# A change to a kernel

A Trainium2 kernel in raw Bass. Each change is traced through the code before it is run; then its result is given, and at the end why.

## The inputs

From the reference program:

~~~python
D_MODEL = 2048
BATCH = 1
SEQ = 256
DEPTH = 2
N_A = DEPTH // 2
N_B = DEPTH - N_A
CHUNK = 128
D_A = D_MODEL
G_A = 16
GD_A = D_A // G_A
N_HEADS = 16
HEAD_DIM = 128
D_B = N_HEADS * HEAD_DIM
BLOCK_Q = 128
D_FF = 5632
CONV_W = 3
EPS = 1e-6
kernel_name = "yoco_gmlp_stickbreaking_hybrid"
_drawn_inputs = setup_inputs
def setup_inputs(seed: int = 0) -> dict:
    key = jax.random.key(seed)
    ks = jax.random.split(key, 24)
    f32 = jnp.float32
    def nrm(k, shape, scale):
        return jax.random.normal(k, shape, f32) * scale
    def gain(k, shape):
        return 1.0 + 0.02 * jax.random.normal(k, shape, f32)
    return {
        "x": jax.random.normal(ks[0], (BATCH, SEQ, D_MODEL), f32),
        "pre_mix_g": gain(ks[1], (DEPTH, D_MODEL)),
        "post_mix_g": gain(ks[2], (DEPTH, D_MODEL)),
        "pre_ffn_g": gain(ks[3], (DEPTH, D_MODEL)),
        "post_ffn_g": gain(ks[4], (DEPTH, D_MODEL)),
        "a_w_in": nrm(ks[5], (N_A, D_MODEL, 2 * D_A), D_MODEL ** -0.5),
        "a_v_norm_g": gain(ks[6], (N_A, D_A)),
        "a_w_spatial": nrm(ks[7], (N_A, G_A, CHUNK, CHUNK), CHUNK ** -0.5),
        "a_b_spatial": gain(ks[8], (N_A, G_A, CHUNK)),
        "a_w_out": nrm(ks[9], (N_A, D_A, D_MODEL), D_A ** -0.5),
        "kv_norm_g": gain(ks[10], (D_MODEL,)),
        "w_k": nrm(ks[11], (D_MODEL, D_B), D_MODEL ** -0.5),
        "w_v": nrm(ks[12], (D_MODEL, D_B), D_MODEL ** -0.5),
        "b_w_q": nrm(ks[13], (N_B, D_MODEL, D_B), D_MODEL ** -0.5),
        "b_w_o": nrm(ks[14], (N_B, D_B, D_MODEL), D_B ** -0.5),
        "ffn_w_up": nrm(ks[15], (DEPTH, D_MODEL, 2 * D_FF), D_MODEL ** -0.5),
        "ffn_conv_w": nrm(ks[16], (DEPTH, CONV_W, 2 * D_FF), CONV_W ** -0.5),
        "ffn_conv_b": nrm(ks[17], (DEPTH, 2 * D_FF), 0.02),
        "ffn_w_down": nrm(ks[18], (DEPTH, D_FF, D_MODEL), D_FF ** -0.5),
    }
def setup_inputs(seed=0):
    import zlib
    import numpy as np
    out = dict(_drawn_inputs(seed))
    spreads = {}
    factors = {'post_ffn_g': 3.572, 'a_v_norm_g': 16.501, 'a_b_spatial': 11.111, 'kv_norm_g': 86.701}
    for name, (base, spread) in spreads.items():
        noise = np.random.default_rng([zlib.crc32(name.encode()), seed]).standard_normal(out[name].shape)
        drawn = base * np.exp(spread * noise) if base else spread * noise
        out[name] = __import__('jax').numpy.asarray(drawn.astype(out[name].dtype))
    for name, factor in factors.items():
        out[name] = (out[name] * factor).astype(out[name].dtype)
    return out
~~~

## The kernel

This version passes the check below. Parts that the changes do not touch are left out, as marked.

~~~python
from contextlib import ExitStack
import concourse.bass as bass
from concourse import mybir
ALU = mybir.AluOpType
ACT = mybir.ActivationFunctionType
AX = mybir.AxisListType
F32 = mybir.dt.float32
F32R = mybir.dt.float32r
P = 128
BLK = 512
UK = 2
RING = 4
EPS = 1e-6
HI, LO = 0, 1
# ... lines 15 to 17 left out
        self.w, self.starts, self.step, self.pairs = w, starts, step, pairs
        self.units = w.shape[0] // (UK * P)
        self.first = before.end if before else 0
        self.block0 = before.block_end if before else 0
        self.end = self.first + 2 * pairs * self.units
        self.block_end = self.block0 + 2 * pairs
    def column(self, i, h):
        return self.starts[h] + i * self.step
    def unit(self, b):
        return self.first + b * self.units
def build_trunk(nc, x, pre_mix_g, post_mix_g, pre_ffn_g, post_ffn_g, a_w_in, a_v_norm_g, a_w_spatial,
                a_b_spatial, a_w_out, kv_norm_g, w_k, w_v, b_w_q, b_w_o, ffn_w_up, ffn_conv_w,
                ffn_conv_b, ffn_w_down, out):
    _, T, D = x.shape
    NH = T // P
    KT = D // P
    G = a_w_spatial.shape[1]
    FF = ffn_w_down.shape[1]
    FT = FF // P
    HEADS = w_k.shape[1] // P
    NB = D // BLK
    TB = BLK // P
    FP = FF // BLK
    TAPS = ffn_conv_w.shape[1]
    PAD = TAPS - 1
    ATT = T + P
    STEPS = HEADS // 2
    LAST = NB - 1
    SCALE = float(P) ** -0.5
    assert T == 2 * P and G == KT and HEADS == KT and a_w_spatial.shape[2] == P
    gate_v = Phase(None, a_w_in[0], (D, D + BLK), 2 * BLK, NB // 2)
    gate_u = Phase(gate_v, a_w_in[0], (0, BLK), 2 * BLK, NB // 2)
    a_out = Phase(gate_u, a_w_out[0], (0, BLK), 2 * BLK, NB // 2)
# ... lines 51 to 54 left out
    v_in = Phase(k_in, w_v, (0, BLK), 2 * BLK, NB // 2)
    b_out = Phase(v_in, b_w_o[0], (0, BLK), 2 * BLK, NB // 2)
# ... lines 57 to 60 left out
    NORMED = (a_out, down0, b_out, down1)
# ... lines 62 to 67 left out
    def place(name, shape, dtype, start):
        return nc.alloc_sbuf_tensor_at(name, [shape[0], *shape[1:]], dtype, offset=start)
# ... lines 70 to 74 left out
    KB = 1024
# ... lines 76 to 80 left out
    x_parts = place("x_parts", [P, KT, 2, T], F32R, x_at)
    post_gain = place("post_gain", [P, D], F32, x_at)
    mixed = place("mixed", [P, NB, NH, BLK], F32, x_at + 16 * KB)
    att = place("att", [P, HEADS, ATT], F32, x_at)
    log_beta = place("log_beta", [P, 2, ATT], F32, x_at + 24 * KB)
    att_exp = place("att_exp", [P, 2, ATT], F32, x_at + 27 * KB)
    arena = region(FT * 2 * T * 4)
    u_t = place("u_t", [P, KT, T], F32, arena)
    v_nat = place("v_nat", [P, NH, G, P], F32, arena + 16 * KB)
    mix_parts = place("mix_parts", [P, KT, 2, T], F32R, arena + 32 * KB)
    ws_t = place("ws_t", [P, G, P], F32, arena + 64 * KB)
    v_gain = place("v_gain", [P, D], F32, arena + 72 * KB)
    bias_row = place("bias_row", [1, G, P], F32, arena + 72 * KB)
    v_square = place("v_square", [P, G, P], F32, arena + 80 * KB)
    ws_nat = place("ws_nat", [P, G, P], F32, arena + 32 * KB)
    gain_rows = place("gain_rows", [P, P], F32, arena + 40 * KB)
    conv_rows = place("conv_rows", [P, 2 * (TAPS + 1), P], F32, arena + 41 * KB)
    g_parts = place("g_parts", [P, FT, 2, T], F32R, arena)
    val = place("val", [P, NH, D], F32, arena)
# ... lines 100 to 106 stand in the diff
    conv = place("conv", [P, TB, T], F32, conv_at)
    v_sum = place("v_sum", [P, NH, G], F32, conv_at + KB)
# ... lines 109 to 116 left out
    ident = sb("ident", [P, P])
    later = sb("later", [P, P])
    ones = sb("ones", [P, P])
    row_scale = sb("row_scale", [P, T])
    mask = sb("mask", [P, ATT])
    NGAIN = 6 * KT
    gains = sb("gains", [P, NGAIN])
    conv_cols = sb("conv_cols", [P, 2, TAPS + 1, 2 * FT])
# ... lines 125 to 136 left out
    with ExitStack() as ctx:
        ps = ctx.enter_context(nc.psum_tensor("ps", [P, 8, BLK], F32))
# ... lines 139 to 154 stand in the diff
        unit_split = sem("unit_split")
        unit_used = sem("unit_used")
        evacuated = sem("evacuated")
# ... lines 158 to 177 left out
        x_turned = sem("x_turned")
        x_hi_ready = sem("x_hi_ready")
        x_ready = sem("x_ready")
# ... lines 181 to 187 left out
        att_dve = sem("att_dve")
        summed = sem("summed")
        weighted = sem("weighted")
        o_hi_ready = sem("o_hi_ready")
# ... lines 192 to 209 stand in the diff
            def load_pair(ph, i, fresh=False):
                for hb in range(2):
                    for u in range(ph.units):
                        k = hb * ph.units + u
                        if not (fresh and k < RING):
                            sp.wait_ge(unit_split, i * (2 * ph.units) + (ph.first + k - RING + 1))
# ... lines 216 to 232 left out
        def _(pool):
# ... lines 234 to 245 left out
            def rsqrt(to, of, n, ready, done, count):
                pool.wait_ge(ready, count)
                pool.tensor_tensor(to, of, half_neg[:, 0:n], ALU.pow).then_inc(done, 1)
            def pre_rsqrt(t):
                rsqrt(pre_scale[:, :], pre_mean[:, :], NH, pre_meaned, pre_scaled, t + 1)
# ... lines 251 to 261 stand in the diff
                pool.wait_ge(v_step, 7 + half)
                if half == 0:
                    pool.wait_ge(v_gain_loaded, 16)
                vh = v_nat[:, half, :, :].rearrange("p g d -> p (g d)")
                pool.tensor_tensor(vh, vh, v_gain[:, :], ALU.mult).then_inc(v_normed, 1)
# ... lines 267 to 280 left out
        def _(act):
            def units(base, a, b):
                for k in range(a, b):
                    slot = k % RING
                    if isinstance(base, int):
                        act.wait_ge(raw_loaded[slot], 16 * ((base + k) // RING + 1))
                    else:
                        act.wait_ge(raw_loaded[slot], base_loads[0] + 16 * (k // RING + 1))
                    if not isinstance(base, int) or base + k >= RING:
                        act.wait_ge(unit_used, base + (k - RING + 1))
                    act.copy(w_hi[:, slot, :, :], raw[:, slot, :, :]).then_inc(unit_hi, 1)
            base_loads = [None]
            def copy_low(ph, block_no, low_no, used, bank, scale=None):
                act.wait_ge(unit_used, used)
                act.wait_ge(evacuated, block_no)
                src = ps[:, bank:bank + TB, T:2 * T]
                ins = act.copy(low[:, :, :], src) if scale is None else act.mul(low[:, :, :], src, scale)
# ... lines 298 to 304 stand in the diff
                    if half == 0:
                        act.wait_ge(half_done, NB * s + b + 1)
                    else:
                        act.wait_ge(unit_used, ph.unit(b + 1))
                    act.activation(junk[:, half, :], ps[:, bank + half, :], ACT.Square,
                                   accum_out=block_sq[:, half, b:b + 1]).then_inc(squared, 1)
            def square_stream(t, c):
                if t:
                    act.wait_ge(h_new, NH * (NB * (t - 1) + c + 1))
                    act.wait_ge(squared, NH * NB * t)
                if t + c:
                    act.wait_ge(pre_squared, NB * t + c)
                for half in range(NH):
                    if t == 0:
                        act.wait_ge(x_loaded[half], 16)
                    last = act.activation(junk[:, half, :], h[:, half, c * BLK:(c + 1) * BLK], ACT.Square,
                                          accum_out=stream_sq[:, half, c:c + 1])
# ... lines 322 to 328 stand in the diff
                        ins = act.activation(to[:, k, HI, :], turned(k), ACT.Copy, scale=gains[:, c:c + 1])
# ... lines 330 to 360 stand in the diff
                                          scale=pre_scale[:, half:half + 1])
                last.then_inc(evacuated, 1)
# ... lines 363 to 366 left out
            U = gate_v.units
# ... lines 368 to 385 left out
            def group_high(g2):
                act.wait_ge(group_gated, g2 + 1)
# ... lines 388 to 399 stand in the diff
                group_high(g2)
            for b in range(1, NB):
                units(a_out.unit(b), 0, RING)
# ... lines 403 to 409 stand in the diff
                act.wait_ge(conv_step, 3 * ff_block + 3)
                if not isinstance(j, int) or j:
# ... lines 412 to 457 left out
            for ph in (q_in, k_in):
                for b in range(NB):
# ... lines 460 to 462 left out
                    done, bank = ph.block0 + b - 1, column_bank((b + 1) % 2)
                    scaled = (ph is q_in) or b == 0
                    copy_low(ph, done, None, ph.unit(b), bank, SCALE if scaled else None)
# ... lines 466 to 472 stand in the diff
                last.then_inc(evacuated, 1)
            def att_softplus_1(j):
                act.wait_ge(scored, j + 1)
                if j:
                    act.wait_ge(att_dve, 5 * (j - 1) + 3)
# ... lines 478 to 482 left out
                act.activation(att_log[:, :, :], att_log[:, :, :], ACT.Ln, bias=1.0).then_inc(att_act, 1)
# ... lines 484 to 513 stand in the diff
                units(b_out.unit(b), RING, U)
# ... lines 515 to 518 left out
        def _(dve):
            def units(base, a, b):
                for k in range(a, b):
                    slot = k % RING
                    dve.wait_ge(unit_hi, base + (k + 1))
                    dve.tensor_tensor(w_lo[:, slot, :, :], raw[:, slot, :, :], w_hi[:, slot, :, :].bitcast(F32),
                                      ALU.subtract).then_inc(unit_split, 1)
# ... lines 526 to 530 left out
            def add_low(to, low_no, bank, scale=None):
                dve.wait_ge(low_copied, low_no)
                src = ps[:, bank:bank + TB, 0:T]
                if scale is None:
                    dve.tensor_tensor(to, src, low[:, :, :], ALU.add).then_inc(evacuated, 1)
                else:
                    dve.scalar_tensor_tensor(out=to, in0=src, scalar=scale, in1=low[:, :, :],
                                             op0=ALU.mult, op1=ALU.add).then_inc(evacuated, 1)
            def scale_tokens(to, block_no, low_no):
                dve.wait_ge(evacuated, block_no + 1)
                dve.tensor_tensor(to, to, row_scale[:, :].unsqueeze(1).to_broadcast([P, TB, T]), ALU.mult
# ... lines 542 to 548 stand in the diff
                                             post_gain[:, b * BLK:(b + 1) * BLK], ALU.mult)
                last.then_inc(evacuated, 1)
            def post_norm(s):
                for half in range(NH):
                    dve.wait_ge(squared, NH * (NB * s + LAST) + half + 1)
# ... lines 554 to 557 left out
            def update_stream(s, c):
                for half in range(NH):
                    if c == 0:
                        dve.wait_ge(post_scaled, NH * s + half + 1)
                        dve.wait_ge(evacuated, NORMED[s].block_end)
                    hc = h[:, half, c * BLK:(c + 1) * BLK]
                    dve.scalar_tensor_tensor(out=hc, in0=mixed[:, c, half, :],
                                             scalar=post_scale[:, half:half + 1], in1=hc,
                                             op0=ALU.mult, op1=ALU.add).then_inc(h_new, 1)
# ... lines 567 to 571 left out
            def pre_diagonals(t):
                dve.wait_ge(pre_scaled, t + 1)
                for half in range(NH):
# ... lines 575 to 589 stand in the diff
                dve.wait_ge(row_spread, t + 1)
# ... lines 591 to 597 stand in the diff
                        ins = dve.scalar_tensor_tensor(out=to[:, k, LO, :], in0=turned(k), scalar=gains[:, c:c + 1],
                                                       in1=to[:, k, HI, :].bitcast(F32),
# ... lines 600 to 618 stand in the diff
                dve.tensor_tensor(v_square[:, :, :], v_nat[:, half, :, :], v_nat[:, half, :, :], ALU.mult
# ... lines 620 to 627 left out
            def norm_v(half):
                dve.wait_ge(v_step, 6)
# ... lines 630 to 639 stand in the diff
            sum_v(0)
            units(gate_u.unit(0), RING + 1, RING + 2)
# ... lines 642 to 658 left out
            def gate_place(g2):
                return v_square[:, :, :].rearrange("p g d -> p (g d)")[:, (g2 % 4) * 2 * T:(g2 % 4 + 1) * 2 * T]
# ... lines 661 to 667 stand in the diff
                dve.wait_ge(group_hi, g2 + 1)
                dve.tensor_tensor(mix_parts[:, 2 * g2:2 * g2 + 2, LO, :],
# ... lines 670 to 692 stand in the diff
                for m in range(TB):
                    tile = i * TB + (part * FT + m)
                    w = conv_cols[:, layer, tap, bass.ds(tile, 1)]
                    src = conv_in[:, m, tap:tap + T]
# ... lines 697 to 727 left out
                                      ).then_inc(g_ready, 1)
# ... lines 729 to 737 stand in the diff
                    units(base, 0, RING)
# ... lines 739 to 755 left out
            for ph in (q_in, k_in):
# ... lines 757 to 766 stand in the diff
                    add_low(to_block, low_no, column_bank((b + 1) % 2), SCALE if to is q_t else None)
# ... lines 768 to 780 left out
            def att_exponent(j):
                dve.wait_ge(summed, j + 1)
                dve.wait_ge(att_dve, 5 * j + 3)
                dve.tensor_tensor(att_exp[:, :, :], log_beta[:, :, :], ps[:, 6:8, 0:ATT], ALU.subtract
                                  ).then_inc(att_dve, 1)
# ... lines 786 to 811 stand in the diff
                units(b_out.unit(b), RING, U)
# ... lines 813 to 815 left out
            for c in range(NB):
# ... lines 817 to 822 stand in the diff
                    for u in range(ph.units):
                        k = hb * ph.units + u
                        slot = k % RING
                        pe.wait_ge(unit_split, i * (2 * ph.units) + (ph.first + k + 1))
                        pe.wait_ge(ready, first_ready + UK * u + UK)
# ... lines 828 to 843 left out
            def tokens_out_unit(ph, i, hb, u, src, bank):
                k = hb * ph.units + u
                slot = k % RING
                for half in range(NH):
                    t0 = half * P
                    for kk in range(UK):
                        kt = UK * u + kk
                        first, last = kt == 0, kt == UK * ph.units - 1
                        to = ps[:, bank + half, :]
                        pe.matmul(to, src[:, kt, HI, t0:t0 + P], w_hi[:, slot, kk, :], start=first, stop=False)
                        pe.matmul(to, src[:, kt, HI, t0:t0 + P], w_lo[:, slot, kk, :], start=False, stop=False)
                        mm = pe.matmul(to, src[:, kt, LO, t0:t0 + P], w_hi[:, slot, kk, :], start=False, stop=last)
                    if half == 0 and last and ph in NORMED:
                        mm.then_inc(half_done, 1)
# ... lines 858 to 871 stand in the diff
                        if t:
                            pe.wait_ge(h_new, NH * (NB * (t - 1) + k // TB + 1))
# ... lines 874 to 929 stand in the diff
            with pe.Fori(0, a_out.pairs) as i:
# ... lines 931 to 937 stand in the diff
                with pe.Fori(0, DOWN[layer].pairs) as i:
# ... lines 939 to 945 stand in the diff
                with pe.Fori(0, k_in.pairs) as i:
                    columns_out(k_in, i, kv_parts, x_ready, KT * 2)
                def score(j):
                    pe.wait_ge(combined, NB + 2 * FP + 2 * NB)
                    if j:
                        pe.wait_ge(att_dve, 5 * (j - 1) + 3)
                    for a in range(2):
                        hd = 2 * j + a
                        pe.matmul(ps[:, 4 + a, 0:T], k_t[:, hd, 0:P], q_t[:, hd, :], start=True, stop=True)
                        mm = pe.matmul(ps[:, 4 + a, T:ATT], k_t[:, hd, P:T], q_t[:, hd, P:T], start=True, stop=True)
                    mm.then_inc(scored, 1)
                def sum_later(j):
                    pe.wait_ge(att_dve, 5 * j + 2)
                    if j:
                        pe.wait_ge(att_dve, 5 * (j - 1) + 4)
                    for a in range(2):
                        pe.matmul(ps[:, 6 + a, 0:ATT], later[:, :], att_sp[:, a, :], start=True, stop=False,
                                  skip_group_check=True)
# ... lines 964 to 992 stand in the diff
        'ffn_conv_b', 'ffn_w_down']
# ... lines 994 to 1007 left out
~~~

## The check

Each version is built for the chip and then run in the instruction-level simulator with its race detector on. The run must end, and the outputs must be finite and agree with the reference within bounds. A version can fail by a data race, a semaphore race, a deadlock, NaN or inf, wrong values, a read of memory that it has not written, or a refusal by the build. The simulator fills memory that was never written with NaN and refuses most reads of bytes that still belong to an earlier tile.

## Change 1, to the kernel above

~~~diff
--- before.py
+++ after.py
@@ -100,7 +100,7 @@
     q_t = place("q_t", [P, HEADS, T], F32, arena + 16 * KB)
     k_t = place("k_t", [P, HEADS, T], F32, arena + 32 * KB)
     kv_parts = place("kv_parts", [P, KT, 2, T], F32R, arena + 48 * KB)
-    o_parts = place("o_parts", [P, KT, 2, T], F32R, arena + 48 * KB)
+    o_parts = place("o_parts", [P, KT, 2, T], F32R, arena + 16 * KB)
     low = sb("low", [P, TB, T])
     conv_in = sb("conv_in", [P, TB, PAD + T])
     conv_at = region(TB * T * 4)
@@ -139,16 +139,19 @@
         def sem(name):
             return ctx.enter_context(nc.semaphore(name))
         x_loaded = [sem(f"x_loaded{i}") for i in range(NH)]
-        rows_loaded = sem("rows_loaded")
+        gains_loaded = sem("gains_loaded")
+        taps_loaded = sem("taps_loaded")
         spatial_loaded = sem("spatial_loaded")
         v_gain_loaded = sem("v_gain_loaded")
         bias_loaded = sem("bias_loaded")
         post_gain_loaded = sem("post_gain_loaded")
         constants = sem("constants")
         spatial_masked = sem("spatial_masked")
-        rows_turned = sem("rows_turned")
+        gains_turned = sem("gains_turned")
+        taps_turned = sem("taps_turned")
         spatial_turned = sem("spatial_turned")
-        columns_ready = sem("columns_ready")
+        gains_ready = sem("gains_ready")
+        taps_ready = sem("taps_ready")
         ws_ready = sem("ws_ready")
         raw_loaded = [sem(f"raw_loaded{i}") for i in range(RING)]
         unit_hi = sem("unit_hi")
@@ -192,18 +195,23 @@
         o_ready = sem("o_ready")
         dve_order = sem("dve_order")
         stored = sem("stored")
-        def token_bank(h_):
-            return 2 * h_
+        def token_bank(ph, h_):
+            return 2 * h_ + (4 if ph is a_out else 0)
+        def mixing_bank(g2):
+            return (g2 + 4) % 8
         def column_bank(h_, flip=0):
             return 4 * ((h_ + flip) % 2)
         def turned(k):
-            if k < 8:
-                return ps[:, k, 0:T]
-            return ps[:, 4 + (k - 8) // 2, (k % 2) * T:(k % 2 + 1) * T]
-        def att_slot(n):
-            part = {1: "scores", 2: "softplus", 0: "weights"}.get(n % 4)
-            j = (n - RING - {"scores": 1, "softplus": 2, "weights": 4}.get(part, 0)) // 4
-            return (part, j) if part and 0 <= j < STEPS else (None, None)
+            return ps[:, 4 + k % 4, 0:T]
+        SCORES, SUMS, EXP_LOG, SOFTPLUS, WEIGHTS = 2, 6, 7, 8, 10
+        V_UNITS = NB * v_in.units
+        WEIGHTED = [29, 29, 29, 29, 31, 31, 34, 34]
+        OUT_SLOT = [33, 33, 34, 34, 35, 35, 38, 38]
+        def weighted_bank(j):
+            return 4 + j % 4
+        def step_at(n, offset):
+            j = (n - offset) // 3
+            return j if (n - offset) % 3 == 0 and 0 <= j < STEPS else None
         block = ctx.enter_context(nc.Block())
         @block.sync
         def _(sp):
@@ -251,11 +259,18 @@
             def load_post_gain(s):
                 pool.dma_start(post_gain[:, :], POST_GAIN[s].unsqueeze(0).to_broadcast([P, D])
                                ).then_inc(post_gain_loaded, 16)
+            pool.dma_start(ws_nat[:, :, :], a_w_spatial[0].rearrange("g t s -> t g s")).then_inc(spatial_loaded, 16)
+            for layer in range(2):
+                row = layer * (TAPS + 1)
+                pool.dma_start(conv_rows[0:2 * FT, row:row + TAPS, :], ffn_conv_w[layer].rearrange("t (f p) -> f t p", p=P)
+                               ).then_inc(taps_loaded, 16)
+                pool.dma_start(conv_rows[0:2 * FT, row + TAPS, :], ffn_conv_b[layer].rearrange("(f p) -> f p", p=P)
+                               ).then_inc(taps_loaded, 16)
+            pool.dma_start(v_gain[:, :], a_v_norm_g[0:1, :].to_broadcast([P, D])).then_inc(v_gain_loaded, 16)
             pre_rsqrt(0)
             pool.wait_ge(spatial_loaded, 16)
             pool.affine_select(out=ws_nat[:, :, :], in_=ws_nat[:, :, :], compare_op=ALU.is_ge, fill=0.0,
                                base=0, pattern=[[0, G], [-1, P]], channel_multiplier=1).then_inc(spatial_masked, 1)
-            pool.dma_start(v_gain[:, :], a_v_norm_g[0:1, :].to_broadcast([P, D])).then_inc(v_gain_loaded, 16)
             rsqrt(v_scale[:, :, :].rearrange("p a g -> p (a g)"), v_mean[:, :, :].rearrange("p a g -> p (a g)"),
                   NH * G, v_step, v_step, 5)
             for half in range(NH):
@@ -298,7 +313,7 @@
                 ins.then_inc(low_copied, 1)
             def square(s, b):
                 ph = NORMED[s]
-                bank = token_bank(b % 2)
+                bank = token_bank(ph, b % 2)
                 if s + b:
                     act.wait_ge(squared, NH * (NB * s + b))
                 for half in range(NH):
@@ -322,7 +337,7 @@
                 last.then_inc(pre_squared, 1)
             def x_high(t, tiles):
                 for k in tiles:
-                    act.wait_ge(x_turned, KT * t + (k + 1 if k < 8 else k // 2 * 2 + 2))
+                    act.wait_ge(x_turned, KT * t + k + 1)
                     for name in PRE_GAIN[t]:
                         to = kv_parts if name == "kv" else x_parts
                         c = GAIN_AT[name] + k
@@ -330,31 +345,28 @@
                     ins.then_inc(x_hi_ready, 1)
             for row, g in ((0, pre_mix_g), (2 * KT, pre_ffn_g)):
                 act.dma_start(gain_rows[row:row + 2 * KT, :], g.rearrange("l (k p) -> (l k) p", p=P)
-                              ).then_inc(rows_loaded, 16)
-            act.dma_start(gain_rows[4 * KT:5 * KT, :], kv_norm_g.rearrange("(k p) -> k p", p=P)).then_inc(rows_loaded, 16)
+                              ).then_inc(gains_loaded, 16)
+            act.dma_start(gain_rows[4 * KT:5 * KT, :], kv_norm_g.rearrange("(k p) -> k p", p=P)).then_inc(gains_loaded, 16)
             act.dma_start(gain_rows[5 * KT:6 * KT, :], a_v_norm_g[0].rearrange("(k p) -> k p", p=P)
-                          ).then_inc(rows_loaded, 16)
-            for layer in range(2):
-                r = layer * (TAPS + 1)
-                act.dma_start(conv_rows[0:2 * FT, r:r + TAPS, :], ffn_conv_w[layer].rearrange("t (f p) -> f t p", p=P)
-                              ).then_inc(rows_loaded, 16)
-                act.dma_start(conv_rows[0:2 * FT, r + TAPS, :], ffn_conv_b[layer].rearrange("(f p) -> f p", p=P)
-                              ).then_inc(rows_loaded, 16)
-            act.dma_start(ws_nat[:, :, :], a_w_spatial[0].rearrange("g t s -> t g s")).then_inc(spatial_loaded, 16)
+                          ).then_inc(gains_loaded, 16)
             def turn_and_split(t, ph):
-                for c in range(NB - 1):
+                x_high(t, range(0, TB))
+                square_stream(t, 0)
+                units(ph.first, RING - 1, RING)
+                for c in (1, 2):
                     x_high(t, range(c * TB, (c + 1) * TB))
                     square_stream(t, c)
                 square_stream(t, NB - 1)
                 units(ph.first, RING, RING + 2)
                 x_high(t, range((NB - 1) * TB, KT))
                 units(ph.first, RING + 2, ph.units)
-            units(0, 0, RING)
+            units(0, 0, RING - 1)
+            act.wait_ge(gains_ready, 1)
             turn_and_split(0, gate_v)
             def gelu_v(b):
                 act.wait_ge(unit_used, gate_v.unit(b + 1))
                 act.wait_ge(pre_scaled, 1)
-                bank = token_bank(b % 2)
+                bank = token_bank(gate_v, b % 2)
                 for half in range(NH):
                     last = act.activation(v_nat[:, half, b * TB:(b + 1) * TB, :].rearrange("p g d -> p (g d)"),
                                           ps[:, bank + half, :], ACT.Gelu_apprx_tanh,
@@ -388,12 +400,13 @@
                 act.copy(mix_parts[:, 2 * g2:2 * g2 + 2, HI, :], v_square[:, :, :].rearrange(
                     "p g d -> p (g d)")[:, (g2 % 4) * 2 * T:(g2 % 4 + 1) * 2 * T].rearrange("p (g t) -> p g t", g=2)
                          ).then_inc(group_hi, 1)
-            units(a_out.first, 0, RING)
+            units(a_out.first, 0, RING - 1)
             copy_low(gate_u, gate_u.block_end - 1, NB, gate_u.end, column_bank(LAST % 2, 1))
-            for g2 in range(3):
+            for g2 in range(2):
                 group_high(g2)
+            units(a_out.first, RING - 1, RING)
             gelu_u(LAST)
-            for g2 in range(3, 4):
+            for g2 in range(2, 4):
                 group_high(g2)
             for g2 in range(4, 8):
                 units(a_out.first, g2, g2 + 1)
@@ -403,7 +416,7 @@
                 square(0, b - 1)
                 units(a_out.unit(b), RING, U)
             def after_normed(s, nxt):
-                units(nxt.first, 0, RING)
+                units(nxt.first, 0, RING - 1)
                 square(s, LAST)
                 turn_and_split(s + 1, nxt)
             def ffn_gate_silu(ff_block, j):
@@ -466,7 +479,7 @@
                     units(ph.unit(b), RING, U)
             def copy_value(b):
                 act.wait_ge(unit_used, v_in.unit(b + 1))
-                bank = token_bank(b % 2)
+                bank = token_bank(v_in, b % 2)
                 for half in range(NH):
                     last = act.activation(val[:, half, b * BLK:(b + 1) * BLK], ps[:, bank + half, :], ACT.Copy,
                                           scale=pre_scale[:, half:half + 1])
@@ -484,30 +497,29 @@
             def att_weight(j):
                 act.wait_ge(att_dve, 5 * j + 4)
                 act.activation(att_exp[:, :, :], att_exp[:, :, :], ACT.Exp).then_inc(att_act, 1)
-            for n in range(v_in.units * NB + RING):
-                ph = v_in if n < v_in.units * NB else b_out
+            def out_high(j):
+                act.wait_ge(weighted, j + 1)
+                act.copy(o_parts[:, 2 * j:2 * j + 2, HI, :], ps[:, weighted_bank(j), :].rearrange("p (a t) -> p a t", a=2)
+                         ).then_inc(o_hi_ready, 1)
+            act.preload_act_table_set("natural_log_exp_and_others")
+            for n in range(V_UNITS + b_out.units):
                 units(v_in.first, n, n + 1)
                 if n == RING - 1:
                     copy_low(k_in, k_in.block_end - 1, None, k_in.end, column_bank(1))
-                if n >= U + RING - 1 and (n - RING + 1) % U == 0:
+                if (n - RING + 1) % U == 0 and 0 < (n - RING + 1) // U <= NB:
                     copy_value((n - RING + 1) // U - 1)
-                part, j = att_slot(n)
-                if part == "scores":
+                j = step_at(n, WEIGHTS)
+                if j is not None:
+                    att_weight(j)
+                j = step_at(n, EXP_LOG)
+                if j is not None:
                     att_softplus_1(j)
-                elif part == "softplus":
+                j = step_at(n, SOFTPLUS)
+                if j is not None:
                     att_softplus_2(j)
-                elif part == "weights":
-                    att_weight(j)
-            att_weight(STEPS - 1)
-            def out_high(j):
-                act.wait_ge(weighted, j + 1)
-                act.copy(o_parts[:, 2 * j:2 * j + 2, HI, :], ps[:, j, :].rearrange("p (a t) -> p a t", a=2)
-                         ).then_inc(o_hi_ready, 1)
-            for j in range(4):
-                out_high(j)
-            for j in range(4, 8):
-                units(b_out.first, j, j + 1)
-                out_high(j)
+                for j in range(STEPS):
+                    if n == OUT_SLOT[j]:
+                        out_high(j)
             for b in range(1, NB):
                 units(b_out.unit(b), 0, RING)
                 square(2, b - 1)
@@ -542,7 +554,7 @@
                                   ).then_inc(combined, 1)
             def gain_block(s, b):
                 dve.wait_ge(post_gain_loaded, 16 * (s + 1))
-                bank = token_bank(b % 2)
+                bank = token_bank(NORMED[s], b % 2)
                 for half in range(NH):
                     dve.wait_ge(squared, NH * (NB * s + b) + half + 1)
                     last = dve.tensor_tensor(mixed[:, b, half, :], ps[:, bank + half, :],
@@ -575,15 +587,20 @@
                     last = dve.tensor_scalar(diag[:, half, :], ident[:, :], pre_scale[:, half:half + 1], None, ALU.mult)
                 last.then_inc(diag_ready, 1)
             def turn_and_split(t, ph):
-                for c in range(NB - 1):
-                    if t:
-                        update_stream(t - 1, c)
-                    x_low(t, range(c * TB, (c + 1) * TB))
                 if t:
-                    update_stream(t - 1, NB - 1)
+                    update_stream(t - 1, 0)
+                x_low(t, range(0, TB))
+                if t:
+                    update_stream(t - 1, 1)
+                units(ph.first, RING - 1, RING)
+                x_low(t, range(TB, 2 * TB))
+                if t:
+                    update_stream(t - 1, 2)
+                    update_stream(t - 1, 3)
+                x_low(t, range(2 * TB, 3 * TB))
                 units(ph.first, RING, RING + 2)
                 pre_means(t)
-                x_low(t, range((NB - 1) * TB, KT))
+                x_low(t, range(3 * TB, KT))
                 pre_diagonals(t)
                 units(ph.first, RING + 2, ph.units)
             def copy_row_scale(t):
@@ -591,7 +608,7 @@
                 dve.tensor_copy(row_scale[:, :], ps[:, 4, 0:T]).then_inc(row_ready, 1)
             def x_low(t, tiles):
                 for k in tiles:
-                    dve.wait_ge(x_hi_ready, KT * t + (k + 1 if k < 8 else k // 2 * 2 + 2))
+                    dve.wait_ge(x_hi_ready, KT * t + k + 1)
                     for name in PRE_GAIN[t]:
                         to = kv_parts if name == "kv" else x_parts
                         c = GAIN_AT[name] + k
@@ -600,19 +617,21 @@
                                                        op0=ALU.mult, op1=ALU.subtract)
                     ins.then_inc(x_ready, 1)
             link(dve.memset(conv_in[:, :, 0:PAD], 0.0))
-            dve.wait_ge(rows_turned, 1)
-            dve.tensor_copy(gains[:, :], ps[:, 6, 0:NGAIN]).then_inc(columns_ready, 1)
-            dve.tensor_copy(conv_cols[:, :, :, :].rearrange("p l t f -> p l (t f)"),
-                            ps[:, 4:6, 0:(TAPS + 1) * 2 * FT]).then_inc(columns_ready, 1)
-            units(0, 0, RING)
-            dve.wait_ge(columns_ready, 2)
+            dve.wait_ge(gains_turned, 1)
+            dve.tensor_copy(gains[:, :], ps[:, 3, 0:NGAIN]).then_inc(gains_ready, 1)
+            units(0, 0, RING - 1)
+            dve.wait_ge(gains_ready, 1)
             turn_and_split(0, gate_v)
             U = gate_v.units
-            units(gate_v.unit(1), 0, 2)
+            units(gate_v.unit(1), 0, 3)
             copy_row_scale(0)
-            units(gate_v.unit(1), 2, U)
-            for b in range(2, NB):
-                units(gate_v.unit(b), 0, U)
+            units(gate_v.unit(1), 3, U)
+            units(gate_v.unit(2), 0, U)
+            units(gate_v.unit(3), 0, RING)
+            dve.wait_ge(taps_turned, 1)
+            dve.tensor_copy(conv_cols[:, :, :, :].rearrange("p l t f -> p l (t f)"),
+                            ps[:, 4:6, 0:(TAPS + 1) * 2 * FT]).then_inc(taps_ready, 1)
+            units(gate_v.unit(3), RING, U)
             def square_v(half):
                 if half == 0:
                     dve.wait_ge(evacuated, gate_v.block_end)
@@ -630,10 +649,11 @@
                 dve.tensor_tensor(v_nat[:, half, :, :], v_nat[:, half, :, :],
                                   v_scale[:, half, :].unsqueeze(2).to_broadcast([P, G, P]), ALU.mult
                                   ).then_inc(v_step, 1)
+            def u_block(b):
+                return u_t[:, b * TB:(b + 1) * TB, :]
             def add_u(b):
-                to = u_t[:, b * TB:(b + 1) * TB, :]
-                add_low(to, b + 1, column_bank(b % 2, 1))
-                scale_tokens(to, gate_u.block0 + b, b + 1)
+                add_low(u_block(b), b + 1, column_bank(b % 2, 1))
+                scale_tokens(u_block(b), gate_u.block0 + b, b + 1)
             units(gate_u.unit(0), 0, RING)
             square_v(0)
             units(gate_u.unit(0), RING, RING + 1)
@@ -661,7 +681,7 @@
             def gate_group(g2):
                 dve.wait_ge(group_mixed, g2 + 1)
                 dve.wait_ge(u_ready, g2 // 2 + 1)
-                dve.tensor_tensor(gate_place(g2), ps[:, g2, :],
+                dve.tensor_tensor(gate_place(g2), ps[:, mixing_bank(g2), :],
                                   u_t[:, 2 * g2:2 * g2 + 2, :].rearrange("p g t -> p (g t)"), ALU.mult
                                   ).then_inc(group_gated, 1)
             def group_low(g2):
@@ -670,23 +690,28 @@
                                   gate_place(g2).rearrange("p (g t) -> p g t", g=2),
                                   mix_parts[:, 2 * g2:2 * g2 + 2, HI, :].bitcast(F32), ALU.subtract
                                   ).then_inc(group_ready, 1)
-            units(a_out.first, 0, RING)
-            add_u(LAST)
-            for g2 in range(4):
-                gate_group(g2)
-                if g2:
-                    group_low(g2 - 1)
+            units(a_out.first, 0, RING - 1)
+            gate_group(0)
+            gate_group(1)
+            add_low(u_block(LAST), LAST + 1, column_bank(LAST % 2, 1))
+            group_low(0)
+            scale_tokens(u_block(LAST), gate_u.block0 + LAST, LAST + 1)
+            group_low(1)
+            units(a_out.first, RING - 1, RING)
+            gate_group(2)
+            gate_group(3)
+            group_low(2)
+            group_low(3)
             for g2 in range(4, 8):
-                group_low(g2 - 1)
                 gate_group(g2)
                 units(a_out.first, g2, g2 + 1)
-            group_low(7)
+                group_low(g2)
             for b in range(1, NB):
                 units(a_out.unit(b), 0, RING)
                 gain_block(0, b - 1)
                 units(a_out.unit(b), RING, U)
             def after_normed(s, nxt):
-                units(nxt.first, 0, RING)
+                units(nxt.first, 0, RING - 1)
                 post_norm(s)
                 turn_and_split(s + 1, nxt)
             def ffn_taps(layer, i, part, tap, ff_block):
@@ -729,9 +754,9 @@
             def ffn_up(layer, s):
                 ph = UP[layer]
                 after_normed(s, ph)
-                units(ph.first, U, U + 2)
+                units(ph.first, U, U + 3)
                 copy_row_scale(s + 1)
-                units(ph.first, U + 2, U + RING)
+                units(ph.first, U + 3, U + RING)
                 ffn_block(layer, 0, 0, ph.first, U, 2 * U)
                 with dve.Fori(1, ph.pairs) as i:
                     base = i * (2 * U) + ph.first
@@ -757,10 +782,10 @@
                 for b in range(NB):
                     if ph is q_in and b == 0:
                         continue
-                    units(ph.unit(b), 0, 2)
+                    units(ph.unit(b), 0, 3)
                     if low_no == NB + 2 * FP:
                         copy_row_scale(2)
-                    units(ph.unit(b), 2, RING)
+                    units(ph.unit(b), 3, RING)
                     low_no += 1
                     to, c = (q_t, (b - 1) % NB) if (ph is q_in or b == 0) else (k_t, b - 1)
                     to_block = to[:, c * TB:(c + 1) * TB, :]
@@ -786,26 +811,25 @@
                 dve.wait_ge(att_act, 4 * j + 4)
                 dve.tensor_tensor(att[:, 2 * j:2 * j + 2, :], att_exp[:, :, :],
                                   mask[:, :].unsqueeze(1).to_broadcast([P, 2, ATT]), ALU.mult).then_inc(att_dve, 1)
-            for n in range(v_in.units * NB + RING):
+            def out_low(j):
+                dve.wait_ge(o_hi_ready, j + 1)
+                dve.tensor_tensor(o_parts[:, 2 * j:2 * j + 2, LO, :],
+                                  ps[:, weighted_bank(j), :].rearrange("p (a t) -> p a t", a=2),
+                                  o_parts[:, 2 * j:2 * j + 2, HI, :].bitcast(F32), ALU.subtract).then_inc(o_ready, 1)
+            for n in range(V_UNITS + b_out.units):
                 units(v_in.first, n, n + 1)
                 if n == RING - 1:
                     add_low(k_t[:, LAST * TB:(LAST + 1) * TB, :], low_no + 1, column_bank(1))
                     scale_tokens(k_t[:, LAST * TB:(LAST + 1) * TB, :], k_in.block_end - 1, low_no + 1)
-                part, j = att_slot(n)
-                if part == "softplus":
+                j = step_at(n, WEIGHTS)
+                if j is not None:
+                    att_exponent(j)
+                j = step_at(n, SOFTPLUS)
+                if j is not None:
                     att_softplus(j)
-                elif part == "weights":
-                    att_exponent(j)
-            att_exponent(STEPS - 1)
-            def out_low(j):
-                dve.wait_ge(o_hi_ready, j + 1)
-                dve.tensor_tensor(o_parts[:, 2 * j:2 * j + 2, LO, :], ps[:, j, :].rearrange("p (a t) -> p a t", a=2),
-                                  o_parts[:, 2 * j:2 * j + 2, HI, :].bitcast(F32), ALU.subtract).then_inc(o_ready, 1)
-            for j in range(4):
-                out_low(j)
-            for j in range(4, 8):
-                units(b_out.first, j, j + 1)
-                out_low(j)
+                for j in range(STEPS):
+                    if n == OUT_SLOT[j]:
+                        out_low(j)
             for b in range(1, NB):
                 units(b_out.unit(b), 0, RING)
                 gain_block(2, b - 1)
@@ -817,6 +841,7 @@
                 update_stream(3, c)
         @block.tensor
         def _(pe):
+            U = gate_v.units
             def columns_out(ph, i, src, ready, first_ready, flip=0, t=None):
                 for hb in range(2):
                     bank = column_bank(hb, flip)
@@ -858,14 +883,16 @@
                 mm.then_inc(unit_used, 1)
             def tokens_out(ph, i, src, ready, count, t=None):
                 for hb in range(2):
-                    for u in range(ph.units):
-                        pe.wait_ge(unit_split, i * (2 * ph.units) + (ph.first + hb * ph.units + u + 1))
-                        pe.wait_ge(ready, count(u))
-                        if u == 0 and t != 0:
-                            pe.wait_ge(evacuated, i * 2 + (ph.block0 + hb - 1))
-                        tokens_out_unit(ph, i, hb, u, src, token_bank(hb))
-                        if t is not None and hb == 0:
-                            turn_rest(t, u)
+                    tokens_out_block(ph, i, hb, src, ready, count, t if hb == 0 else None)
+            def tokens_out_block(ph, i, hb, src, ready, count, t=None):
+                for u in range(ph.units):
+                    pe.wait_ge(unit_split, i * (2 * ph.units) + (ph.first + hb * ph.units + u + 1))
+                    pe.wait_ge(ready, count(u))
+                    if u == 0 and not (ph is gate_v and isinstance(i, int) and i == 0):
+                        pe.wait_ge(evacuated, i * 2 + (ph.block0 + hb - 1))
+                    tokens_out_unit(ph, i, hb, u, src, token_bank(ph, hb))
+                    if t is not None:
+                        turn_rest(t, u)
             def turn(t, tiles):
                 for k in tiles:
                     if k % TB == 0:
@@ -874,56 +901,62 @@
                         else:
                             pe.wait_ge(x_loaded[0], 16)
                             pe.wait_ge(x_loaded[1], 16)
-                    if k >= 8:
-                        pe.wait_ge(x_ready, KT * t + 4 + (k - 8) // 2 + 1)
+                    if k >= 4:
+                        pe.wait_ge(x_ready, KT * t + k - 4 + 1)
                     for half in range(NH):
                         tr = pe.transpose(turned(k)[:, half * P:(half + 1) * P], h[:, half, k * P:(k + 1) * P],
                                           ident[:, :])
                     tr.then_inc(x_turned, 1)
             def turn_rest(t, u):
+                if u == 0:
+                    turn(t, range(4, 8))
                 if u == 1:
                     turn(t, range(8, 12))
                 if u == 3:
                     turn(t, range(12, KT))
-                if u == 5:
+                if u == 6:
                     pe.wait_ge(diag_ready, t + 1)
                     for half in range(NH):
                         mm = pe.matmul(ps[:, 4, half * P:(half + 1) * P], ones[:, :], diag[:, half, :],
                                        start=True, stop=True)
                     mm.then_inc(row_spread, 1)
-            def turn_first(t):
-                turn(t, range(0, 8))
-                pe.wait_ge(x_ready, KT * t + 4)
             pe.wait_ge(constants, 8)
-            pe.wait_ge(rows_loaded, 16 * 8)
-            for r in range(2 * (TAPS + 1)):
-                c = (r % (TAPS + 1)) * 2 * FT
-                pe.transpose(ps[:, 4 + r // (TAPS + 1), c:c + 2 * FT], conv_rows[0:2 * FT, r, :],
-                             ident[0:2 * FT, 0:2 * FT])
-            pe.transpose(ps[:, 6, 0:NGAIN], gain_rows[0:NGAIN, :], ident[0:NGAIN, 0:NGAIN]).then_inc(rows_turned, 1)
-            pe.wait_ge(columns_ready, 2)
-            turn_first(0)
+            pe.wait_ge(gains_loaded, 16 * 4)
+            pe.transpose(ps[:, 3, 0:NGAIN], gain_rows[0:NGAIN, :], ident[0:NGAIN, 0:NGAIN]).then_inc(gains_turned, 1)
+            turn(0, range(0, 4))
+            pe.wait_ge(gains_ready, 1)
             tokens_out(gate_v, 0, x_parts, x_ready, lambda u: UK * u + UK, t=0)
             pe.wait_ge(spatial_masked, 1)
             pe.wait_ge(row_ready, 1)
             for g in range(G):
                 tr = pe.transpose(ps[:, 4 + g // 4, (g % 4) * P:(g % 4 + 1) * P], ws_nat[:, g, :], ident[:, :])
             tr.then_inc(spatial_turned, 1)
-            with pe.Fori(1, gate_v.pairs) as i:
-                tokens_out(gate_v, i, x_parts, x_ready, lambda u: UK * u + UK)
-            pe.wait_ge(ws_ready, 1)
+            for hb in range(2):
+                tokens_out_block(gate_v, 1, hb, x_parts, x_ready, lambda u: UK * u + UK)
+                if hb == 0:
+                    pe.wait_ge(ws_ready, 1)
+                    pe.wait_ge(taps_loaded, 16 * 4)
+                    for row in range(2 * (TAPS + 1)):
+                        c = (row % (TAPS + 1)) * 2 * FT
+                        tr = pe.transpose(ps[:, 4 + row // (TAPS + 1), c:c + 2 * FT], conv_rows[0:2 * FT, row, :],
+                                          ident[0:2 * FT, 0:2 * FT])
+                    tr.then_inc(taps_turned, 1)
+            pe.wait_ge(taps_ready, 1)
             with pe.Fori(0, gate_u.pairs) as i:
                 columns_out(gate_u, i, x_parts, x_ready, 0, flip=1)
             pe.wait_ge(v_normed, NH)
             pe.wait_ge(bias_loaded, 16)
-            pe.wait_ge(evacuated, gate_u.block_end)
+            pe.wait_ge(evacuated, gate_u.block_end - 1)
             for g2 in range(G // 2):
+                if g2 == 4:
+                    pe.wait_ge(evacuated, gate_u.block_end)
+                bank = mixing_bank(g2)
                 for j in range(4):
-                    pe.matmul(ps[:, g2, j * P:(j + 1) * P], ones[0:1, :], bias_row[0:1, 2 * g2 + j // 2, :],
+                    pe.matmul(ps[:, bank, j * P:(j + 1) * P], ones[0:1, :], bias_row[0:1, 2 * g2 + j // 2, :],
                               start=(j == 0), stop=False, skip_group_check=True)
                 for j in range(4):
                     g, chunk = 2 * g2 + j // 2, j % 2
-                    mm = pe.matmul(ps[:, g2, j * P:(j + 1) * P], v_nat[:, chunk, g, :], ws_t[:, g, :],
+                    mm = pe.matmul(ps[:, bank, j * P:(j + 1) * P], v_nat[:, chunk, g, :], ws_t[:, g, :],
                                    start=False, stop=(j == 3), skip_group_check=True)
                 mm.then_inc(group_mixed, 1)
             pe.wait_ge(group_gated, 4)
@@ -931,7 +964,7 @@
                 tokens_out(a_out, i, mix_parts, group_ready, lambda u: u + 1)
             for layer in range(2):
                 t = 1 + 2 * layer
-                turn_first(t)
+                turn(t, range(0, 4))
                 columns_out(UP[layer], 0, x_parts, x_ready, KT * t, t=t)
                 with pe.Fori(1, FP) as i:
                     columns_out(UP[layer], i, x_parts, x_ready, KT * t)
@@ -939,7 +972,7 @@
                     tokens_out(DOWN[layer], i, g_parts, g_ready, lambda u: layer * FP + (UK * u + 1) // TB + 1)
                 if layer == 1:
                     break
-                turn_first(2)
+                turn(2, range(0, 4))
                 columns_out(q_in, 0, x_parts, x_ready, KT * 2, t=2)
                 with pe.Fori(1, q_in.pairs) as i:
                     columns_out(q_in, i, x_parts, x_ready, KT * 2)
@@ -964,29 +997,43 @@
                         mm = pe.matmul(ps[:, 6 + a, P:T], ones[:, :], att_sp[:, a, T:ATT], start=False, stop=True,
                                        skip_group_check=True)
                     mm.then_inc(summed, 1)
-                for n in range(v_in.units * NB):
-                    hb, u = n // v_in.units % 2, n % v_in.units
-                    pe.wait_ge(unit_split, v_in.first + n + 1)
-                    if u == 0:
-                        pe.wait_ge(evacuated, v_in.block0 + n // v_in.units - 1)
-                    tokens_out_unit(v_in, 0, hb, u, kv_parts, token_bank(hb))
-                    if n % 4 == 0 and n:
-                        sum_later(n // 4 - 1)
-                    if n % 4 == 0:
-                        score(n // 4)
-                sum_later(STEPS - 1)
-                pe.wait_ge(evacuated, v_in.block_end)
-                pe.wait_ge(att_dve, 5 * STEPS)
-                for j in range(STEPS):
+                def weight_values(j):
+                    pe.wait_ge(evacuated, v_in.block0 + j // 2 + 1)
+                    pe.wait_ge(att_dve, 5 * STEPS)
+                    if j >= 4:
+                        pe.wait_ge(o_ready, j - 3)
+                    bank = weighted_bank(j)
                     for a in range(2):
                         hd = 2 * j + a
-                        pe.matmul(ps[:, j, a * T:(a + 1) * T], val[:, 0, hd * P:(hd + 1) * P], att[:, hd, 0:T],
+                        pe.matmul(ps[:, bank, a * T:(a + 1) * T], val[:, 0, hd * P:(hd + 1) * P], att[:, hd, 0:T],
                                   start=True, stop=False, skip_group_check=True)
-                        mm = pe.matmul(ps[:, j, a * T + P:(a + 1) * T], val[:, 1, hd * P:(hd + 1) * P],
+                        mm = pe.matmul(ps[:, bank, a * T + P:(a + 1) * T], val[:, 1, hd * P:(hd + 1) * P],
                                        att[:, hd, T:ATT], start=False, stop=True, skip_group_check=True)
                     mm.then_inc(weighted, 1)
-                pe.wait_ge(o_ready, 4)
-                with pe.Fori(0, b_out.pairs) as i:
+                for n in range(V_UNITS + b_out.units):
+                    b, u = n // U, n % U
+                    hb = b % 2
+                    pe.wait_ge(unit_split, v_in.first + n + 1)
+                    if b < NB:
+                        if u == 0:
+                            pe.wait_ge(evacuated, v_in.block0 + b - 1)
+                        tokens_out_unit(v_in, 0, hb, u, kv_parts, token_bank(v_in, hb))
+                    else:
+                        pe.wait_ge(o_ready, u + 1)
+                        if u == 0:
+                            pe.wait_ge(evacuated, b_out.block0 - 1)
+                        tokens_out_unit(b_out, 0, 0, u, o_parts, token_bank(b_out, 0))
+                    j = step_at(n, SUMS)
+                    if j is not None:
+                        sum_later(j)
+                    j = step_at(n, SCORES)
+                    if j is not None:
+                        score(j)
+                    for j in range(STEPS):
+                        if n == WEIGHTED[j]:
+                            weight_values(j)
+                tokens_out_block(b_out, 0, 1, o_parts, o_ready, lambda u: u + 1)
+                with pe.Fori(1, b_out.pairs) as i:
                     tokens_out(b_out, i, o_parts, o_ready, lambda u: u + 1)
 _INS = ['x', 'pre_mix_g', 'post_mix_g', 'pre_ffn_g', 'post_ffn_g', 'a_w_in', 'a_v_norm_g', 'a_w_spatial',
         'a_b_spatial', 'a_w_out', 'kv_norm_g', 'w_k', 'w_v', 'b_w_q', 'b_w_o', 'ffn_w_up', 'ffn_conv_w',
~~~

### Trace

**1. Hunks.**
- `o_parts` moves to arena+16 KiB.
- `rows_*`/`columns_*` semaphores split into gains and taps.
- `token_bank(ph, h_)`: a_out uses banks 4-7. `mixing_bank` is (g2+4)%8. `turned(k)` uses bank 4+k%4.
- Attention slot tables replace `att_slot`.
- Pool now issues the spatial, taps and v_gain DMAs; ACT keeps the four gain DMAs.
- `x_high`/`x_low` wait per tile; `turn_and_split` is reordered on ACT and DVE, with three early units.
- The a_out group order changes on ACT and DVE.
- The v_in/attention/b_out loop becomes 40 units on ACT, DVE and PE.
- PE: `tokens_out_block`, `turn_rest`, gains in bank 3, taps mid gate_v, a split evacuation wait.

**2. Startup counts.** Gains: two DMAs in the loop plus two more give 64, and PE waits `16 * 4`. Taps: two per layer, 64, matched. The gains transpose fills bank 3, 96 columns; DVE copies it. PE's `turn(0, range(0, 4))` uses banks 4-7 meanwhile, and `pe.wait_ge(gains_ready, 1)` precedes gate_v, whose hb=1 writes banks 2-3. ACT reads `gains` behind its own new wait, and DVE behind another. Closed.

**3. Turning in four banks.** Tile k+4 reuses tile k's bank; PE waits `x_ready, KT * t + k - 4 + 1`, meaning tile k-4's low part is done, and that waited on its high part. The row spread at u==6 writes bank 4, last held by tile 12. `diag_ready` comes after DVE's `x_low(t, range(3 * TB, KT))`, so tile 12 has been read.

**4. Can the new order lock up?** U is 2048/256 = 8.
- PE: tiles 0-3, unit 0, tiles 4-7, unit 1, tiles 8-11, units 2-3, tiles 12-15.
- - DVE: units 0-2, `post_norm`, update 0, x_low 0-3, update 1, unit 3, x_low 4-7, updates 2-3, x_low 8-11, units 4-5, means, x_low 12-15, diagonals, units 6-7.

Unit 0 needs split 1 and x_ready 2, present. Tiles 4-7 need x_ready 1-4 and `h_new` for c=1, from update 1. Unit 3 needs split 4, issued before x_low 4-7. Tiles 12-15 need x_ready 12. ACT's unit 4 waits for PE unit 0, already past; its last `square_stream` needs update 3, which DVE issues before x_low 8-11. PE unit 6 needs split 7, after the diagonals. Every wait points backwards.

DVE then takes units 8-10 before `copy_row_scale`. ACT's unit 10 needs PE units 0-6, and PE issues the row spread straight after unit 6. No cycle.

**5. Overlay of `mixed` and `x_parts`.** Tiles 8-9 lie on mixed block 0, and 14-15 on block 3. Tile 8's high write follows `turn`, which waits for update c=2; tiles 12-15 follow c=3. The updates that read those blocks have therefore completed. After a_out, banks 4-7 hold its blocks 2 and 3; does turning overwrite them? `update_stream` waits `evacuated, NORMED[s].block_end` at c=0 before any `h_new`. Safe.

**6. Spatial and taps.** Taps land in banks 4-5, 352 columns each, after block 2, behind `ws_ready`. DVE stops for `taps_turned` after units 24-27, which PE does not need earlier. PE waits `taps_ready` before gate_u uses bank 4. DVE's later reads of `conv_cols` are ordered through PE's `taps_ready` wait, gate_u and `group_mixed`. The ACT lines that copy the spatial weights are left out; were that copy issued only after gate_v's late units, PE would stall, and the print cannot settle this.

Pool's DMAs fill ws_nat at 32 KiB, conv_rows at 41 KiB and v_gain at 72 KiB: disjoint. The select still waits `spatial_loaded`.

**7. Mixing.** With flip=1, gate_u block 2 is in banks 4-7 and block 3 in 0-3. Groups 0-3 write 4-7 after `gate_u.block_end - 1`; groups 4-7 write 0-3 after `block_end`. a_out starts in 4-5 after `group_gated, 4`. The Trainium skill makes two engines on one PSUM bank and quadrant a collision; these waits separate them.

Order: DVE gates 0 and 1, then `add_low` needs ACT's `copy_low`, which depends on neither gate. ACT's group_high 0-1 then feed group_low 0-1. `gate_group(4)` reuses place 0 after `group_low(0)`, which waited for ACT. ACT's unit 4 needs PE a_out unit 0, needing four gates and group_ready 1: available.

**8. Attention steps.** score(j) is at PE n=3j+2, sum at 3j+6, ACT's exp/log at 3j+7, softplus at 3j+8, weights at 3j+10. ACT at n=3j+10 runs weight(j) before softplus_1(j+1), keeping the `att_act` count. DVE runs softplus(j), exponent(j), softplus(j+1), so `att_dve` grows three then two as its waits expect.

score(j) waits for softplus(j-1), at DVE n=3j+5. ACT's unit there needs only PE units through 3j+1, done. sum(j) waits for exponent(j-1) at DVE 3j+7, needing sum(j-1) at PE 3j+3. At j=0, PE n=2 waits for the last `k_t` block, handled at DVE n=3; unit 3 reuses a slot free since k_in ended. No loop.

**9. Weighted values.** At n=29, j=0..3 wait att_dve 40, from DVE n=31, whose ACT unit needs PE units through 27. Banks 4-7 are then free of scores and sums. Value blocks 0-1 were copied at ACT n=11 and 19.

At n=31, j=4,5 need o_ready 1 and 2, from slot 33; ACT unit 33 needs PE units through 29. At n=34, j=6,7 need o_ready 3 and 4 (slot 34, PE units through 30) and value block 3 (ACT n=35, units through 31). b_out units 36-37 need o_ready 5-6 (slot 35), and 38-39 need 7-8 (slot 38, PE through 34). All reachable. b_out bank 0 waits for value block 2, and banks 2-3 for block 3.

**10. `o_parts`.** It is 16·2·256·4 = 32 KiB, at 16-48 KiB: exactly q_t and k_t. Its first write waits `weighted`, which PE issues after all scores; the Trainium skill has matmuls complete in program order. kv_parts at 48 KiB, still read through unit 31, is no longer overlaid; val fills 0-16 KiB.

The pool's gate for `load_post_gain(2)` is left out; its 8 KiB covers att heads 0-5, read at n=29, before b_out begins. `mixed` covers later heads, written only after b_out block 0, after n=34.

**11. Weighing.** No printed line fails. `act.preload_act_table_set` names a builder call whose existence the print does not show, and step 6's unseen copy remains open. The riskiest new access is the `o_parts` write over q_t/k_t while v_in still runs, closed by `act.wait_ge(weighted, j + 1)` behind `pe.wait_ge(att_dve, 5 * STEPS)`. The version is expected to pass.

Verdict before the run: it passes the check (chance of passing: 84 in 100).

### Result

The version passed the check.

## Why change 1 passed

A near version failed with a data race:

~~~text
RaceCondition: Single-core race (core 0)
READ(gains_91) without proper synchronization with prior op WRITE(gains_91) which is DVE instruction #2, but this READ is only synchronized with DVE instructions through #0.
Prior Instruction I-4143 : DVE TensorCopy wait:S[gains_turned]>=1 out=[dt.float32@gains_91_set:[[96, 128], [1, 96]]] in=[dt.float32@ps_set+1536:[[4096, 128], [1, 96]]]  update:S[gains_ready]++1
Current Instruction I-2088 : ACT Activation wait:S[x_turned]>=1 out=[dt.float32r@x_parts_53_set:[[8192, 128], [1, 256]]] in=[dt.float32@ps_set+2048:[[4096, 128], [1, 256]], 0, dt.float32@gains_91_set:[[96, 128], [1, 1]], 0] func=ActivationFunctionType.Copy  update:S[x_hi_ready]++1
~~~

From that version to this one:

~~~diff
--- before.py
+++ after.py
@@ -362,4 +362,5 @@
                 units(ph.first, RING + 2, ph.units)
             units(0, 0, RING - 1)
+            act.wait_ge(gains_ready, 1)
             turn_and_split(0, gate_v)
             def gelu_v(b):
~~~

The near version broke at the first use of `gains`. The change moves `turn(0, range(0, 4))` ahead of `pe.wait_ge(gains_ready, 1)`, so PE can raise `x_turned` before DVE has copied bank 3 into `gains`. In the kernel before the change PE waited `columns_ready, 2` before `turn_first(0)`, so `x_turned` also vouched for the gains; that protection is gone. `x_high` waits only for `x_turned` and then reads `gains[:, c:c + 1]` as its scale.

The line that restores the order is ACT's `act.wait_ge(gains_ready, 1)`, placed before `turn_and_split(0, gate_v)`. The near version differs by exactly that line. Its message names the pair: I-4143, the DVE copy from `ps_set+1536` (bank 3) that updates `gains_ready`, and I-2088, the ACT activation on `ps_set+2048` (bank 4, tile 0), which waits only `S[x_turned]>=1`.

The rule, that a cross-engine read needs a wait reaching its producer, is shown by the message; the Trainium skill also has engines synchronize only through semaphores. DVE's own reads sit behind `dve.wait_ge(gains_ready, 1)`.

The trace in hindsight. The forecast was right. Step 2 decided it: it saw the gains copied while PE turns tiles, and closed ACT's read with "its own new wait", the line the near version lacks. It did not say that `x_turned` had stopped carrying that order. Recounted: 64 for each load, score, sum and weight slots 3j+2, 3j+6 and 3j+10, `att_dve` 40 at DVE n=31, and `o_parts` over 16-48 KiB.

Steps 6, 10 and 11 left three doubts: the unseen ACT copy of the spatial weights, the pool's gate for `load_post_gain(2)`, and the `preload_act_table_set` call. The pass settles them for the build and the simulator; a run on a chip is not run.

To carry over. When a change moves an engine's work ahead of a wait, check each consumer of that work's semaphore for data it had been getting ordered through that wait, and find a wait of the consumer that reaches the real producer, directly or through another engine's wait.
